# A change to a kernel

A Trainium2 kernel in raw Bass. Each change is traced through the code before it is run; then its result is given, and at the end why.

## The inputs

From the reference program:

~~~python
D_MODEL = 1024
BATCH = 1
SEQ = 128
DEPTH = 2
DEC_BATCH = 1
DEC_SEQ = 512
PAST_LEN = 128
GRID_W = 64
HEAD_DIM = 64
NA_HEADS = 8
NA_WIN_R = 8
NA_WIN_C = 16
GQA_HEADS = 8
GQA_KV_HEADS = 2
BRANCH_W = 512
N_BRANCH = 4
CONV_K = 3
POOL_WINDOWS = (2, 4, 8, 16)
POOL_GROUPS = 4
POOL_GW = BRANCH_W // POOL_GROUPS
N_EXPERTS = 16
EXPERT_FF = 1024
EC_CAPACITY = 2
Q_BLOCK = 128
ROPE_THETA = 10000.0
LN_EPS = 1e-6
RMS_EPS = 1e-6
N_MOD = 6
ADA_INIT = 0.5
DEEPNORM_ALPHA = (2 * DEPTH) ** 0.25
DEEPNORM_BETA = (8 * DEPTH) ** -0.25
NA_W = NA_HEADS * HEAD_DIM
GQA_QW = GQA_HEADS * HEAD_DIM
GQA_KW = GQA_KV_HEADS * HEAD_DIM
IN_SIZES = (NA_W, NA_W, NA_W, GQA_QW, GQA_KW, GQA_KW, BRANCH_W, BRANCH_W, BRANCH_W, BRANCH_W, N_BRANCH * D_MODEL)
IN_OFFSETS = tuple(int(v) for v in np.cumsum(IN_SIZES)[:-1])
IN_W = int(sum(IN_SIZES))
kernel_name = "hybrid_diffusion_gated_branch_trunk_step"
~~~

The reference program's inputs, by name, type and shape:

~~~text
x_prompt: float32 [1, 128, 1024]
x_sample: float32 [1, 512, 1024]
cache_na_k: float32 [1, 2, 128, 8, 64]
cache_na_v: float32 [1, 2, 128, 8, 64]
cache_gqa_k: float32 [1, 2, 128, 2, 64]
cache_gqa_v: float32 [1, 2, 128, 2, 64]
c: float32 [1, 1024]
c_ctx: float32 [1024]
w_ada: float32 [2, 1024, 6144]
b_ada: float32 [2, 6144]
w_in: float32 [2, 1024, 8448]
na_rpb: float32 [2, 8, 15, 31]
qn_g: float32 [2, 64]
kn_g: float32 [2, 64]
conv_w: float32 [2, 3, 512]
conv_b: float32 [2, 512]
pool_w: float32 [2, 4, 128, 128]
pool_scale: float32 [2, 512]
w_branch: float32 [2, 4, 512, 1024]
w_out: float32 [2, 1024, 1024]
ln1_g: float32 [2, 1024]
ln1_b: float32 [2, 1024]
ln2_g: float32 [2, 1024]
ln2_b: float32 [2, 1024]
w_router: float32 [2, 1024, 16]
w_gate: float32 [2, 16, 1024, 1024]
w_up: float32 [2, 16, 1024, 1024]
w_down: float32 [2, 16, 1024, 1024]
~~~

## The kernel

This version passes the check below. Parts that the changes do not touch are left out, as marked.

~~~python
from contextlib import ExitStack
import numpy as np
import concourse.bass as bass
from concourse import mybir
F32 = mybir.dt.float32
F32R = mybir.dt.float32r
BF16 = mybir.dt.bfloat16
U32 = mybir.dt.uint32
ALU = mybir.AluOpType
ACT = mybir.ActivationFunctionType
AX = mybir.AxisListType
P = 128
BANK = 512
D = 1024
DK = D // P
DEPTH = 2
LAT, CTX, PAST = 512, 128, 128
TOK = LAT + CTX
NT = TOK // P
NLT = LAT // P
HT = TOK // 2
GW = 64
GR = LAT // GW
HD = 64
NH = 8
# ... lines 26 to 29 left out
NE = 16
FF = 1024
FK = FF // P
CAP_L = 2 * LAT // NE
CAP_C = 2 * CTX // NE
CAP = CAP_L + CAP_C
# ... lines 36 to 44 left out
BIAS_W = KC + QC
# ... lines 46 to 51 left out
SLOT = DK * BANK
# ... lines 53 to 58 left out
SLOTS += [("wo", 0), ("wo", 1)]
# ... lines 60 to 66 left out
def slot_of(key):
    s = SLOTS.index(key)
# ... lines 69 to 74 left out
PRODUCT_NO = {key: n for n, key in enumerate(PRODUCTS)}
# ... lines 76 to 79 left out
def slot_key(key):
    kind, g = key
# ... lines 82 to 91 left out
def build_program(nc, x_sample, x_prompt, cna_k, cna_v, cg_k, cg_v, cond, small, w_ada, w_main, w_gkv,
# ... lines 93 to 95 left out
    with ExitStack() as ctx:
# ... lines 97 to 114 left out
        rope = sb("rope", [P, NLT, 2, HD])
        corr = sb("corr", [P, 4, 16])
        gate_cols = sb("gate_cols", [P, 32])[:, :]
        eps = sb("eps", [P, 1])
# ... lines 119 to 121 left out
        router = sb("router", [P, DK, NE])
# ... lines 123 to 129 left out
        mv = sb("mv", [P, 2, NT, 2])
        std = sb("std", [P, 2, NT])
        rstd = sb("rstd", [P, 2, NT])
        lg = sb("lg", [P, NT, 4 + NE])
        aff = sb("aff", [P, NT, NE])
        rsum = aff[:, :, :].rearrange("p a b -> p (a b)")[:, 0:NATT]
        vals = sb("vals", [NE, CAP])
        idx_u = sb("idx_u", [NE, CAP], U32)
        idx_f = sb("idx_f", [NE, CAP])
        idx_t = sb("idx_t", [CAP, NE + 1], U32)
        g_t = sb("g_t", [CAP, NE + 1])
        idx_cur = sb("idx_cur", [CAP, 2], U32)
        g_cur = sb("g_cur", [CAP, 2])
        class Carve:
            def __init__(self, arena, size):
                self.arena, self.size, self.at = arena, size, 0
            def take(self, *dims):
                n = int(np.prod(dims))
                a = self.arena[:, self.at:self.at + n]
                self.at += n
                assert self.at <= self.size, (self.at, self.size)
# ... lines 151 to 157 left out
        bias_at = c.at
        bias = c.take(NH, GR, BIAS_W)
        vwin_at = c.at
# ... lines 161 to 173 left out
        merged = c.take(DK, TOK)
        sg = c.take(2, TOK)
        prod = c.take(2, TOK)
        br_high_at = c.at
        c.take(BK, TOK)
        br_high = shared_r[:, br_high_at:c.at].rearrange("p (a b) -> p a b", a=BK)
        lnb = shared[:, c.at:c.at + D]
        L_high_at = c.at
# ... lines 182 to 184 left out
        affT = sg.rearrange("p a b -> p (a b)")[0:NE, 0:TOK]
# ... lines 186 to 193 left out
        hid_at = m.at
# ... lines 195 to 209 left out
        adarow = work[0:2, 0:2 * BANK].rearrange("p (a b) -> p a b", a=2)
# ... lines 211 to 216 left out
        vstage = br[:, 3].rearrange("p a b -> p (a b)")[:, 0:NLT * BW].rearrange("p (t n) -> p t n", t=NLT)
# ... lines 218 to 220 left out
        x1 = brf[:, 2048:4096].rearrange("p (a b) -> p a b", a=2)
        xa = brf[:, 4096:6144].rearrange("p (a b) -> p a b", a=2)
# ... lines 223 to 231 left out
        acc = [ctx.enter_context(nc.psum_tensor(f"acc{i}", [P, 2, BANK], F32)) for i in range(4)]
        accf = [a[:, :, :].rearrange("p a b -> p (a b)") for a in acc]
# ... lines 234 to 236 left out
        x1_scr = nc.dram_tensor("x1_scr", [TOK, D], F32, kind="Internal").ap()
        y_acc = nc.dram_tensor("y_acc", [TOK, D], F32, kind="Internal").ap()
        def out_rows(t):
            return y_sample[0, t * P:(t + 1) * P, :] if t < NLT else y_prompt[0, :, :]
# ... lines 241 to 255 left out
        x1_out = [sem(f"x1_out{i}") for i in range(2)]
# ... lines 257 to 327 left out
        y_full = sem("y_full")
        z_free = sem("z_free")
        var_ready = sem("var_ready")
        std1_ready = sem("std1_ready")
        x1_ready = sem("x1_ready")
        xa_ready = sem("xa_ready")
        x1T_full = sem("x1T_full")
        xmT_ready = sem("xmT_ready")
        r_full = sem("r_full")
        negl_ready = sem("negl_ready")
        el_ready = sem("el_ready")
        aff_ready = sem("aff_ready")
        affT_full = sem("affT_full")
        affT_copied = sem("affT_copied")
# ... lines 342 to 369 left out
        def unit(key, semaphore, count):
            freed_by[key] = (semaphore, count)
            plan.append(key)
# ... lines 373 to 396 left out
                unit(("g", t), g_copied, 2 * t + 2)
            for n in STEP_PRODUCTS[t]:
                kind, f = PROJ[n]
                unit(PROJ[n], pool_copied if kind == "pool" else c_copied, f + 1)
            if t >= 1:
                unit(("gt", t - 1), gt_copied, 2 * (t - 1) + 2)
        unit(("gc",), gc_copied, 1)
        for f in range(BK):
            unit(("ch", f), u_ready, f + 1)
            unit(("mix", f), mix_copied, f + 1)
        for f in range(BK):
            unit(("cb", f), conv_ready, f + 1)
        AFTER_ATT = len(plan)
        for g in range(4 * DK):
            unit(("L", g), sig_ready, g + 1)
            unit(("B", g), prod_done, g + 1)
        for t in range(NT + 3):
            if t < NT:
                unit(("y", t), z_free, t + 1)
            if 2 <= t < NT + 2:
                unit(("r", t - 2), el_ready, t - 1)
            if t >= 3:
                unit(("affT", t - 3), affT_copied, t - 2)
            if 1 <= t < NT + 1:
                unit(("x1T", t - 1), xmT_ready, DK * t)
        unit(("sel",), sel_ready, 2)
        at = {key: n for n, key in enumerate(plan)}
        place = [n % 3 if n < AFTER_ATT else (n - AFTER_ATT) % 3 for n in range(len(plan))]
        place[at["cb", 2]], place[at["cb", 3]] = 2, 3
        def last_user(n):
            first = 0 if n < AFTER_ATT else AFTER_ATT
            users = [i for i in range(first, n) if place[i] == place[n]]
            return users[-1] if users else None
        def pair(key):
            return place[at[key]]
        def scores_at(a):
            return accf[(a % 4) // 2][:, (a % 2) * BANK:] if a < NA_UNITS else accf[a % 2]
        def turned_at(a):
            return acc[2][:, a % 2, :] if a < NA_UNITS else accf[2]
        def out_at(block):
            return acc[3][:, block % 2, :]
        def turned_free(a):
            return (pt_copied_act, a + 1) if a < NA_UNITS else (pt_copied_dve, a - NA_UNITS + 1)
        def halves(key):
            return acc[pair(key)][:, :, 0:HT]
        def by_half(a):
            return a.rearrange("p (a b) -> p a b", a=2)
        def released(key):
            kind, n = key
            if kind == "ada":
                return ada_done, n + 1
            if kind == "wo":
                return y_full, NT
            if kind == "gkv":
                return g_full, NT
            return product_done, max(PRODUCT_NO[p] for p in PRODUCTS if slot_key(p) == key) + 1
        def done(n):
            return product_done, n + 1
        def weight_tile(n):
# ... lines 456 to 458 left out
            width = 2 * P if kind == "gkv" else BANK
# ... lines 460 to 478 left out
        def value_tile(a, j):
# ... lines 480 to 484 left out
            tile = NT - 1 if b == NB else j if j < NLT else NT
            return gv[:, tile, g * HD:(g + 1) * HD]
        def bias_of(h, b):
            last = bias[:, h, GR - 1, BIAS_W - 1 - BIAS_AT[b]:BIAS_W - BIAS_AT[b]]
            return bc(last, (-BIAS_W, GR), (-1, KC))
        def group_cols(g):
            return slice(0, LAT) if g == 0 else slice(LAT, TOK)
        with nc.Block() as block:
# ... lines 493 to 502 left out
            def _(dve):
                nc.vector.memset(eps[:], EPS).then_inc(const_ready, 1)
# ... lines 505 to 508 left out
        with nc.Fori(0, DEPTH) as layer:
            with nc.Block() as block:
                @block.sync
                def _(sp):
                    src = {"ada": lambda i: w_ada[layer, i], "gkv": lambda i: w_gkv[layer],
                           "gate": lambda i: w_gate_in[layer, i], "wb": lambda i: w_branch[layer, i],
                           "wo": lambda i: w_out[layer, i]}
# ... lines 516 to 519 left out
                    for n, key in enumerate(SLOTS):
                        r, use = slot_of(key)
                        a = src[key[0]](key[1])
# ... lines 523 to 525 left out
                        if key == ("cb", 0):
                            sp.wait_ge(g_full, NT)
                            for row in range(GR):
                                for rr in range(GR):
                                    a = bias_rows[layer]
                                    sp.dma_start(bias[row:P:GR, :, rr, :],
                                                 bass.AP(a.tensor, a.offset + (row + rr) * 64,
                                                         [[1, QC], [15 * 64, NH], [1, BIAS_W]])).then_inc(bias_in, 16)
                        if n == 0:
                            sp.dma_start(xstage[:, 0:NLT, :], y_sample[0].rearrange("(t p) n -> p t n", p=P))\
                                .then_inc(x_in, 16)
                            sp.dma_start(xstage[:, NLT, :], y_prompt[0]).then_inc(x_in, 16)
# ... lines 538 to 547 left out
                    for n in range(EXP_RING):
                        if n < RING:
                            sp.wait_ge(*released([key for key in SLOTS if slot_of(key)[0] == n][-1]))
# ... lines 551 to 559 left out
                    last = NE // EXPERTS_IN_BODY - 1
# ... lines 561 to 566 left out
                def _(pe):
                    def acquire(key):
                        n = last_user(at[key])
                        if n is not None:
                            pe.wait_ge(*freed_by[plan[n]])
                        return accf[pair(key)]
                    def arrived(key):
                        r, use = slot_of(key)
# ... lines 575 to 579 left out
                    def product(key, rhs, groups=((0, HT), (BANK, HT))):
                        n = PRODUCT_NO[key]
                        pe.wait_ge(w_ready, n + 1)
                        out = acquire(key)
# ... lines 584 to 610 left out
                    for i in range(ADA_SLOTS):
                        w = arrived(("ada", i))
                        out = acquire(("ada", i))
                        for k in range(DK):
                            mm = nc.tensor.matmul(out[0:2, 0:BANK], cvec[:, k, :], w[:, k * BANK:(k + 1) * BANK],
# ... lines 616 to 768 left out
                            product(("L", 0), h_cols)
                        if a >= 0:
                            values(a)
                        if a % NH == 1 and a > NH:
                            turn_block(a // NH - 1)
                    turn_block(NBLK - 1)
                    def branch_cols(n):
                        def rhs(k, i):
                            high, low = br_high[:, k, :], br_r[:, n, k, :]
                            if n == 0:
                                if i == 0:
                                    return tuple(a[:, 0:LAT].rearrange("p (b i r) -> p r b i", b=NB, i=QC)
                                                 for a in (high, low))
                                return high[:, LAT:TOK], low[:, LAT:TOK]
                            return high[:, i * HT:(i + 1) * HT], low[:, i * HT:(i + 1) * HT]
                        return rhs
                    pe.wait_ge(ot_copied, NBLK)
                    pe.wait_ge(*turned_free(NATT - 1))
                    for g in range(4 * DK):
                        n = merge_unit(g)[0]
                        if g:
                            product(("L", g), h_cols)
                        pe.wait_ge(br_ready, BK * (n + 1))
                        if n == 0:
                            product(("B", g), branch_cols(n), ((0, LAT), (LAT, CTX)))
                        else:
                            product(("B", g), branch_cols(n))
# ... lines 796 to 810 stand in the diff
                            for k in range(DK):
                                mm = nc.tensor.matmul(out[:, 0:NE], xmT[:, t % 2, k, :], router[:, k, :],
                                                      start=(k == 0), stop=(k == DK - 1))
                            mm.then_inc(r_full, 1)
                        if t >= 3:
                            pe.wait_ge(aff_ready, t - 2)
                            out = acquire(("affT", t - 3))
                            nc.tensor.transpose(out[0:NE, 0:P], aff[:, t - 3, :], ident[:]).then_inc(affT_full, 1)
                        if 1 <= t < NT + 1:
                            pe.wait_ge(x1_ready, t)
                            out = acquire(("x1T", t - 1))
                            for k in range(DK):
# ... lines 823 to 828 stand in the diff
                    nc.tensor.transpose(out[0:CAP, NE:2 * NE], vals[:, :], ident[0:NE, 0:NE]).then_inc(sel_full, 1)
                    def split_block(i, n):
                        pe.wait_ge(exp_ready, splits(i, n))
                        return exp_high[n % HIGHS], exp_slot_r[n % EXP_RING]
                    def three(out, x_high, x_low, w_high, w_low, start, stop):
                        nc.tensor.matmul(out, x_high, w_high, start=start, stop=False)
                        nc.tensor.matmul(out, x_high, w_low, start=False, stop=False)
                        return nc.tensor.matmul(out, x_low, w_high, start=False, stop=stop)
                    def half_product(i, j, part, pair_no, half):
                        w_high, w_low = split_block(i, PER_EXPERT * j + part)
                        for k in range(DK):
                            rows, cols = slice(k * CAP, (k + 1) * CAP), slice(k * BANK, (k + 1) * BANK)
                            mm = three(acc[pair_no][0:CAP, half, :], xs_high[:, j, rows], xsT_r[:, j, rows],
                                       w_high[:, cols], w_low[:, cols], k == 0, k == DK - 1)
                        mm.then_inc(part_done[part], 1)
                    def down_product(i, j, half):
                        n = PER_EXPERT * j + 4 + half
                        if half == 0:
                            w_high, w_low = split_block(i, n)
                        else:
                            pe.wait_ge(exp_full[n % EXP_RING], arrivals(i, n))
                            w = exp_slot[n % EXP_RING]
                        for c in range(2):
                            for k in range(4):
                                rows = slice(k * CAP, (k + 1) * CAP)
                                cols = slice(k * D + c * BANK, k * D + (c + 1) * BANK)
                                out = acc[2][0:CAP, c, :]
# ... lines 856 to 861 left out
                    def turn_hidden(half):
                        for k in range(4):
                            mm = nc.tensor.transpose(acc[3][:, 0, k * CAP:(k + 1) * CAP],
                                                     hdn[:, half * BANK + k * P:half * BANK + (k + 1) * P],
# ... lines 866 to 874 left out
                    pe.wait_ge(gather_done, layer * (16 * (NE + 1)) + 16)
# ... lines 876 to 878 left out
                    with pe.Fori(0, NE // EXPERTS_IN_BODY) as i:
                        for j in range(EXPERTS_IN_BODY):
# ... lines 881 to 893 left out
                            pe.wait_ge(gather_done, layer * (16 * (NE + 1)) + i * (16 * EXPERTS_IN_BODY) + 16 * (j + 2))
# ... lines 895 to 906 left out
                def _(act):
# ... lines 908 to 925 left out
                    for i in range(ADA_SLOTS):
# ... lines 927 to 929 left out
                        nc.scalar.activation(adarow[:, i % 2, :], accf[pair(("ada", i))][0:2, 0:BANK], copy)\
                            .then_inc(ada_copied, 1)
                        if i == 0:
                            for t in range(NT):
                                act.wait_ge(xt_full, t + 1)
                                nc.scalar.activation(hT[:, :, t * P:(t + 1) * P],
                                                     accf[pair(("xt", t))].rearrange("p (k n) -> p k n", k=DK), copy)\
# ... lines 937 to 944 left out
                    for f in range(BK):
                        high_ahead_of(PRODUCT_NO["q", f])
                        a = acc[pair(("q", f))]
# ... lines 948 to 957 left out
                    nc.scalar.activation(grow[:], accf[pair(("gateT",))][0:32, 0:P], copy).then_inc(gateT_copied, 1)
# ... lines 959 to 963 left out
                    for f in range(BK):
                        high_ahead_of(PRODUCT_NO["v", f])
                        nc.scalar.activation(by_half(vT[:, f, :]), halves(("v", f)), copy).then_inc(vraw_copied, 1)
                        if f == 0:
                            act.wait_ge(kc_full, 1)
                            nc.scalar.activation(na_kT[:, :, TOK:TOK + PAST],
                                                 accf[pair(("kc",))][:, 0:BW].rearrange("p (f n) -> p f n", f=BK), copy)\
                                .then_inc(kc_copied, 1)
                            act.wait_ge(ks_full, 1)
                            nc.scalar.activation(k_state, accf[pair(("ks",))][:, 0:BW], copy).then_inc(ks_copied, 1)
# ... lines 974 to 979 left out
                    for t in range(NT):
                        act.wait_ge(v_full, t + 1)
                        nc.scalar.activation(vstage[:, t, :] if t < NLT else vctx, accf[pair(("vt", t))][:, 0:BW], copy)\
# ... lines 983 to 993 left out
                    for t in range(NT + 1):
                        if t < NT:
                            act.wait_ge(g_full, t + 1)
                            a = accf[pair(("g", t))]
# ... lines 998 to 1002 left out
                            nc.scalar.activation(qk_std[:, t, :], qk_ss[:, t, :], ACT.Sqrt, bias=eps[:, 0:1],
# ... lines 1004 to 1011 left out
                        if t >= 1:
                            act.wait_ge(gt_full, t)
                            a = accf[pair(("gt", t - 1))]
# ... lines 1015 to 1026 left out
                    nc.scalar.activation(gkT[:, :, TOK:TOK + PAST],
                                         accf[pair(("gc",))][:, 0:2 * P].rearrange("p (f n) -> p f n", f=KVH), copy)\
                        .then_inc(gc_copied, 1)
                    act.wait_ge(small_in, 16)
                    for f in range(4):
                        high_weights(PRODUCT_NO["ch", f] + 1)
                        act.wait_ge(mix_full, f + 1)
                        nc.scalar.activation(br[:, 3, f, :], accf[pair(("mix", f))][:, 0:TOK], copy,
                                             scale=smallp[:, 64 + f:65 + f]).then_inc(mix_copied, 1)
                    def load_windows(first):
                        for b in range(first, first + 2):
                            for half in range(2):
                                rows = v_scr.rearrange("(r c) n -> r c n", c=GW)[4 * half:4 * half + 4,
                                                                               KEY_COL[b]:KEY_COL[b] + KC, :]
                                act.dma_start(vwin[:, 2 * b + half, :], rows).then_inc(vwin_in[first // 2], 16)
# ... lines 1042 to 1048 left out
                    def exps(a):
# ... lines 1050 to 1053 left out
                        nc.scalar.activation(probs[:, a % 3, 0:n], scores_at(a)[:, 0:n], ACT.Exp,
                                             bias=negmax[:, a:a + 1], accum_out=sums[:, a:a + 1])\
# ... lines 1056 to 1090 left out
                    def load_ln(n, dst, signal):
                        a = ln_p[layer, n]
                        act.dma_start(dst, bass.AP(a.tensor, a.offset, [[0, P], [1, D]])).then_inc(signal, 16)
                    for g in range(2):
                        act.dma_start(gate1[:, g, :].rearrange("p (k n) -> p k n", k=DK),
                                      bass.AP(gate_scr.tensor, gate_scr.offset + g * P, [[0, P], [2 * P, DK], [1, P]]))\
                            .then_inc(gate1_in, 16)
                    for g in range(4 * DK):
                        if g + 1 < 4 * DK:
                            high_weights(PRODUCT_NO["L", g + 1])
                            high_weights(PRODUCT_NO["B", g + 1])
                        if g and g % DK == 0:
                            act.wait_ge(*done(PRODUCT_NO["B", g - 1]))
                            high_branch(g // DK)
                        act.wait_ge(*done(PRODUCT_NO["L", g]))
                        if g >= 2:
                            act.wait_ge(prod_done, g - 1)
                        nc.scalar.activation(by_half(sg[:, g % 2, :]), halves(("L", g)), ACT.Sigmoid)\
                            .then_inc(sig_ready, 1)
                    def load_x(t):
                        if t >= 2:
                            act.wait_ge(z_free, t - 1)
                        act.dma_start(xin[:, t % 2, :], out_rows(t)).then_inc(xin_in[t % 2], 16)
                    act.wait_ge(prod_done, 4 * DK)
                    act.wait_ge(merged_add, 3 * DK)
                    load_ln(0, lng, ln1_in)
                    load_ln(1, lnb, ln1_in)
# ... lines 1118 to 1133 stand in the diff
                                                 bias=lg[:, t - 2, 1:2], accum_out=lg[:, t - 2, 2:3])\
                                .then_inc(el_ready, 1)
                        if 1 <= t < NT + 1:
                            act.wait_ge(x1T_full, t)
                            if t >= 3:
                                act.wait_ge(r_full, t - 2)
                            g = 0 if t - 1 < NLT else 1
                            for k in range(DK):
                                nc.scalar.activation(xmT[:, (t - 1) % 2, k, :],
# ... lines 1143 to 1148 stand in the diff
                    load_ln(2, lng, ln2_in)
                    load_ln(3, lnb, ln2_in)
                    act.wait_ge(y_full, NT)
                    for g, lo, hi in ((0, 0, CAP_L), (1, CAP_L, CAP)):
                        act.dma_start(gate2[lo:hi, :].rearrange("p (k n) -> p k n", k=DK),
                                      bass.AP(gate_scr.tensor, gate_scr.offset + (16 + g) * P,
                                              [[0, hi - lo], [2 * P, DK], [1, P]])).then_inc(gate2_in, 16)
                    def high_block(i, n, first=False):
                        act.wait_ge(exp_full[n % EXP_RING], arrivals(i, n))
                        if not first:
                            act.wait_ge(*multiplied(i, n - HIGHS))
                        nc.scalar.activation(exp_high[n % HIGHS], exp_slot[n % EXP_RING], copy).then_inc(exp_high_ready, 1)
                    act.wait_ge(*done(len(PRODUCTS) - 1))
                    for p in range(2):
                        act.wait_ge(x1_out[p], 32 * ((NT + 1 - p) // 2))
                    high_block(0, 0, first=True)
                    high_block(0, 1, first=True)
                    def experts_act(i, last):
                        for j in range(EXPERTS_IN_BODY):
                            e1 = i * EXPERTS_IN_BODY + (j + 1)
                            e2 = i * (2 * EXPERTS_IN_BODY) + 2 * (j + 1)
                            n = PER_EXPERT * j
                            def silu(half):
                                cols = slice(half * BANK, (half + 1) * BANK)
                                act.wait_ge((gate0_done, gate1_done)[half], e1)
                                act.wait_ge(hidden_ready, e2 - 1 + half)
                                nc.scalar.activation(act_s[:, cols], acc[0][0:CAP, half, :], ACT.Silu)\
# ... lines 1176 to 1192 left out
                    with act.Fori(0, NE // EXPERTS_IN_BODY - 1) as i:
                        experts_act(i, False)
                    experts_act(NE // EXPERTS_IN_BODY - 1, True)
                    act.wait_ge(scatter_done, layer * (16 * NE) + 16 * NE)
                    for t in range(2):
                        act.dma_start(xin[:, t % 2, :], y_acc[t * P:(t + 1) * P, :]).then_inc(zin_in[t % 2], 16)
                    for t in range(NT):
                        act.wait_ge(var2_ready, t + 1)
                        nc.scalar.activation(std[:, 1, t:t + 1], mv[:, 1, t, 1:2], ACT.Sqrt, bias=eps[:, 0:1])\
                            .then_inc(std2_ready, 1)
                        act.wait_ge(x2_ready, t + 1)
                        act.dma_start(out_rows(t), x1[:, t % 2, :]).then_inc(x2_out[t % 2], 16)
                        if t + 2 < NT:
                            act.dma_start(xin[:, t % 2, :], y_acc[(t + 2) * P:(t + 3) * P, :]).then_inc(zin_in[t % 2], 16)
# ... lines 1207 to 1209 left out
                def _(dve):
                    v = nc.vector
                    chained = [0]
                    def link(ins):
                        chained[0] += 1
                        ins.then_inc(dve_step, 1)
                        dve.wait_ge(dve_step, chained[0])
# ... lines 1217 to 1226 left out
                    link(modulation(0, 16, o_bank))
                    link(v.tensor_scalar(mod[:, :, 8:16], mod[:, :, 8:16], 1.0, None, ALU.add))
                    dve.wait_ge(xt_copied, NT)
                    for k in range(DK):
                        for g in range(2):
                            x = hT[:, k, group_cols(g)]
                            v.tensor_scalar(x, x, mod[:, g, 8 + k:9 + k], mod[:, g, k:k + 1], ALU.mult, ALU.add)\
# ... lines 1234 to 1253 left out
                    for t in range(NT):
                        x = gtok[:, t % 2, 0:640]
                        dve.wait_ge(g_copied, 2 * t + 2)
                        link(v.tensor_tensor(t1, x, x, ALU.mult))
                        v.tensor_reduce(qk_ss[:, t, :], t1.rearrange("p (h d) -> p h d", d=HD), AX.X, ALU.add)\
                            .then_inc(ss_ready, 1)
                        dve.wait_ge(std_ready, t + 1)
                        link(v.reciprocal(qk_rstd[:, t, :], qk_std[:, t, :]))
                        xh = x.rearrange("p (h d) -> p h d", d=HD)
                        link(v.tensor_tensor(xh, xh, bc(qk_rstd[:, t, :], (1, 10), (0, HD)), ALU.mult))
                        link(v.tensor_tensor(xh[:, 0:NH, :], xh[:, 0:NH, :], bc(gain[:, 0, :], (0, NH), (1, HD)), ALU.mult))
                        link(v.tensor_tensor(xh[:, NH:10, :], xh[:, NH:10, :], bc(gain[:, 1, :], (0, KVH), (1, HD)), ALU.mult))
                        if t < NLT:
                            link(v.tensor_tensor(t1.rearrange("p (h d) -> p h d", d=HD), xh,
                                                 bc(rope[:, t, 0, :], (0, 10), (1, HD)), ALU.mult))
                            link(v.tensor_tensor(t2.rearrange("p (h d) -> p h d", d=HD), xh,
                                                 bc(rope[:, t, 1, :], (0, 10), (1, HD)), ALU.mult))
                            x4, c4, s4 = (z.rearrange("p (h q n) -> p h q n", h=20, q=2) for z in (x, t1, t2))
                            link(v.tensor_tensor(x4[:, :, 0, :], c4[:, :, 0, :], s4[:, :, 1, :], ALU.subtract))
                            link(v.tensor_tensor(x4[:, :, 1, :], s4[:, :, 0, :], c4[:, :, 1, :], ALU.add))
# ... lines 1274 to 1283 left out
                    for i in range(3):
                        link(v.memset(pu[i], 0.0))
                    def pooling(f, win):
# ... lines 1287 to 1290 left out
                        link(v.tensor_copy(u[:, 8:8 + LAT], br[:, 3, f, 0:LAT]))
                        link(v.tensor_copy(u[:, 24 + LAT:24 + TOK], br[:, 3, f, LAT:TOK]))
                        link(v.tensor_tensor(wa[:, 1:PW], u[:, 0:PW - 1], u[:, 1:PW], ALU.add))
                        cur, other, step, lo = wa, wb, 1, 1
                        while 2 * step < win:
                            lo += step
                            link(v.tensor_tensor(other[:, lo:PW - lo + 1], cur[:, lo - step:PW - lo + 1 - step],
                                                 cur[:, lo + step:PW - lo + 1 + step], ALU.add))
                            cur, other, step = other, cur, 2 * step
                        for at0, n in ((8, LAT), (24 + LAT, CTX)):
                            e = bc(cur[:, at0:at0 + 1], (n - 8, 2), (1, 8))
                            link(v.tensor_tensor(e, e, corr[:, f, :].rearrange("p (a b) -> p a b", a=2), ALU.mult))
                        for at0, n, o in ((8, LAT, 0), (24 + LAT, CTX, LAT)):
                            ins = v.scalar_tensor_tensor(out=br[:, 3, f, o:o + n], in0=cur[:, at0:at0 + n],
                                                         scalar=1.0 / win, in1=u[:, at0:at0 + n],
                                                         op0=ALU.mult, op1=ALU.subtract)
                            if o == 0:
                                link(ins)
                        ins.then_inc(pool_ready, 1)
                    for f, win in enumerate(POOL_WINDOWS):
# ... lines 1311 to 1315 left out
                        v.tensor_tensor(u, halves(("ch", f)), u, ALU.mult).then_inc(u_ready, 1)
                    def conv_product(f):
                        dve.wait_ge(*done(PRODUCT_NO["cb", f]))
                        v.tensor_tensor(by_half(br[:, 2, f, :]), halves(("cb", f)), by_half(conv_y), ALU.mult)\
                            .then_inc(conv_ready, 1)
                    dve.wait_ge(pool_ready, 4)
                    for f in range(BK):
# ... lines 1323 to 1329 left out
                        link(v.tensor_scalar(conv_y, u, tap[1], smallp[:, 60 + f:61 + f], ALU.mult, ALU.add))
                        for lo, hi in ((0, LAT), (LAT, TOK)):
                            link(v.scalar_tensor_tensor(out=conv_y[:, lo + 1:hi], in0=u[:, lo:hi - 1], scalar=tap[0],
                                                        in1=conv_y[:, lo + 1:hi], op0=ALU.mult, op1=ALU.add))
                            link(v.scalar_tensor_tensor(out=conv_y[:, lo:hi - 1], in0=u[:, lo + 1:hi], scalar=tap[2],
                                                        in1=conv_y[:, lo:hi - 1], op0=ALU.mult, op1=ALU.add))
                        if f < BK - 1:
                            conv_product(f)
                    def maxima(a):
# ... lines 1339 to 1342 left out
                        if kind == "na" and b < NB:
# ... lines 1344 to 1346 left out
                            link(v.tensor_tensor(win, win, bias_of(h, b), ALU.add))
                        v.reduce_max(negmax[:, a:a + 1], out[:, 0:n], AX.X, negate=True).then_inc(rowmax_ready, 1)
                    def block_norm(j):
                        dve.wait_ge(pv_done, NH * (j + 1))
                        link(v.reciprocal(rsum[:, NH * j:NH * (j + 1)], sums[:, NH * j:NH * (j + 1)]))
                        if j >= 2:
                            dve.wait_ge(ot_full, j - 1)
                        v.tensor_tensor(otok[:, j % 2, :].rearrange("p (h d) -> p h d", d=HD),
                                        out_at(j).rearrange("p (h d) -> p h d", d=HD),
                                        bc(rsum[:, NH * j:NH * (j + 1)], (1, NH), (0, HD)), ALU.mult)\
# ... lines 1357 to 1381 left out
                    for g in range(4 * DK):
                        if g + 1 < 4 * DK:
                            low_weights(PRODUCT_NO["L", g + 1])
                            low_weights(PRODUCT_NO["B", g + 1])
                        n, _, d = merge_unit(g)
                        if g and g % DK == 0:
                            low_branch(n)
                        a = accf[pair(("B", g))][:, 0:TOK] if n == 0 else halves(("B", g))
                        gates = sg[:, g % 2, :] if n == 0 else by_half(sg[:, g % 2, :])
                        dve.wait_ge(sig_ready, g + 1)
                        dve.wait_ge(*done(PRODUCT_NO["B", g]))
                        if n == 0:
                            v.tensor_tensor(merged[:, d, :], a, gates, ALU.mult).then_inc(prod_done, 1)
                            continue
                        if added:
                            dve.wait_ge(merged_add, added)
                        added += 1
                        v.tensor_tensor(by_half(prod[:, g % 2, :]), a, gates, ALU.mult).then_inc(prod_done, 1)
                        dve.wait_ge(prod_done, g + 1)
                        v.tensor_tensor(merged[:, d, :], merged[:, d, :], prod[:, g % 2, :], ALU.add)\
                            .then_inc(merged_add, 1)
                    def layer_norm(n, t, z, out, var_ready, std_ready, got):
                        for j in range(2):
                            link(v.bn_stats(stats[:, n, t, 6 * j:6 * j + 6], z[:, j * BANK:(j + 1) * BANK]))
                        v.bn_aggr(mv[:, n, t, :], stats[:, n, t, :]).then_inc(var_ready, 1)
                        dve.wait_ge(std_ready, t + 1)
                        link(v.reciprocal(rstd[:, n, t:t + 1], std[:, n, t:t + 1]))
                        link(v.tensor_scalar(z, z, mv[:, n, t, 0:1], rstd[:, n, t:t + 1], ALU.subtract, ALU.mult))
                        link(v.tensor_tensor(z, z, lng, ALU.mult))
# ... lines 1411 to 1417 stand in the diff
                            dve.wait_ge(y_full, t + 1)
                            link(v.tensor_tensor(z, accf[pair(("y", t))], gate1[:, g, :], ALU.mult))
                            dve.wait_ge(xin_in[t % 2], 16 * (t // 2 + 1))
                            v.scalar_tensor_tensor(out=z, in0=xin[:, t % 2, :], scalar=ALPHA, in1=z,
                                                   op0=ALU.mult, op1=ALU.add).then_inc(z_free, 1)
                            dve.wait_ge(z_free, t + 1)
                            if t >= 2:
                                dve.wait_ge(x1T_full, t - 1)
                                dve.wait_ge(x1_out[t % 2], 32 * (t // 2))
                            layer_norm(0, t, z, x1[:, t % 2, :], var_ready, std1_ready, x1_ready)
# ... lines 1428 to 1455 stand in the diff
                    dve.wait_ge(sel_full, 1)
                    a = accf[pair(("sel",))]
                    link(v.tensor_copy(idx_t[:, NE:NE + 1], a[0:CAP, 0:1]))
                    link(v.tensor_copy(g_t[:, NE:NE + 1], a[0:CAP, NE:NE + 1]))
                    v.tensor_copy(idx_t[:, 0:NE], a[0:CAP, 0:NE]).then_inc(sel_ready, 1)
                    v.tensor_copy(g_t[:, 0:NE], a[0:CAP, NE:2 * NE]).then_inc(sel_ready, 1)
                    dve.wait_ge(sel_ready, 2)
                    dve.sem_inc(hidden_ready, 2)
                    dve.sem_inc(ye_ready, 1)
                    def choose(e, j, first):
                        v.tensor_copy(idx_cur[:, j:j + 1], idx_t[:, bass.ds(e, 1)]).then_inc(first, 1)
                        v.tensor_copy(g_cur[:, j:j + 1], g_t[:, bass.ds(e, 1)]).then_inc(sel_cur, 1)
                    def modulate(b, half, sem_, count):
                        x = xsT[:, b, :]
                        def parts(a, base, step):
                            return bc(a[:, base:base + 1], (CAP, 4), (1, step))
                        for vec, op in ((32 + 4 * half, ALU.mult), (24 + 4 * half, ALU.add)):
                            for g, c0, n in ((0, 0, CAP_L), (1, CAP_L, CAP_C)):
                                dst = parts(x, 4 * CAP * half + c0, n)
                                src = parts(acc[3][:, 1, :], c0, n) if op == ALU.mult else dst
                                v.tensor_tensor(dst, src, bc(mod[:, g, vec:vec + 1], (1, 4), (0, n)), op)\
                                    .then_inc(sem_, 1)
                            dve.wait_ge(sem_, count + (2 if op == ALU.mult else 4))
                        cols = slice(4 * CAP * half, 4 * CAP * (half + 1))
                        v.tensor_copy(xs_high[:, b, cols], x[:, cols]).then_inc(sem_, 1)
                        dve.wait_ge(sem_, count + 5)
# ... lines 1482 to 1497 left out
                    def experts_dve(i, last):
                        for j in range(EXPERTS_IN_BODY):
# ... lines 1500 to 1504 left out
                            def hidden(half):
                                cols = slice(half * BANK, (half + 1) * BANK)
                                dve.wait_ge((up0_done, up1_done)[half], e1)
                                dve.wait_ge(silu_done, e2 + 1 + half)
                                v.tensor_tensor(hdn[:, cols], acc[1][0:CAP, half, :], act_s[:, cols], ALU.mult)\
# ... lines 1510 to 1530 left out
                            v.scalar_tensor_tensor(out=ye[:, j, :], in0=accf[2][0:CAP, :], scalar=g_cur[:, j:j + 1],
                                                   in1=gate2, op0=ALU.mult, op1=ALU.mult).then_inc(ye_ready, 1)
                    with dve.Fori(0, NE // EXPERTS_IN_BODY - 1) as i:
                        experts_dve(i, False)
                    experts_dve(NE // EXPERTS_IN_BODY - 1, True)
                    dve.wait_ge(ln2_in, 32)
                    for t in range(NT):
# ... lines 1538 to 1540 left out
                        layer_norm(1, t, xin[:, t % 2, :], x1[:, t % 2, :], var2_ready, std2_ready, x2_ready)
                @block.gpsimd
                def _(pool):
                    pool.sem_inc(ye_free, 2)
                    for p in range(2):
                        pool.wait_ge(x1_out[p], 32 * ((NT + 1 - p) // 2))
                    def gather(j):
                        pool.indirect_dma_start(xs[:, j, :], None, x1_scr,
# ... lines 1549 to 1552 left out
                    with pool.Fori(0, NE // EXPERTS_IN_BODY) as i:
                        for j in range(EXPERTS_IN_BODY):
# ... lines 1555 to 1560 left out
                            pool.indirect_dma_start(y_acc, bass.IndirectOffsetOnAxis(ap=idx_cur[:, j:j + 1], axis=0),
                                                    ye[:, j, :], None, compute_op=ALU.add).then_inc(scatter_done, 16)
                            pool.wait_ge(scatter_done, layer * (16 * NE) + i * (16 * EXPERTS_IN_BODY) + 16 * (j + 1))
                            pool.sem_inc(ye_free, 1)
                    pool.wait_ge(gather_done, layer * (16 * (NE + 1)) + 16 * (NE + 1))
            nc.multi_engine_barrier(nc.engines, sems_to_clear=range(cleared_from.num, cleared_to.num + 1))
def layout(inputs):
    a = {k: np.asarray(v) for k, v in inputs.items()}
# ... lines 1569 to 1576 left out
    gate, up = (blocks(a[n], DK, BANK) for n in ("w_gate", "w_up"))
    down = a["w_down"].reshape(DEPTH, NE, 2, 4, P, D).swapaxes(3, 4).reshape(DEPTH, NE, 2, P, SLOT)
# ... lines 1579 to 1585 left out
    gates = w_in[:, :, offs[-1]:].reshape(L, D, 4, 2, BANK).transpose(0, 3, 2, 1, 4)
    out = {
# ... lines 1588 to 1594 left out
        "w_ada": blocks(a["w_ada"], DK, BANK),
        "w_main": np.stack([blocks(col[n], DK, BANK)[:, 0] for n in MAIN if n != "gkv"], axis=1),
        "w_gkv": blocks(np.concatenate([col["gk"], col["gv"]], axis=-1), DK, 2 * P)[:, 0],
        "w_gate_in": blocks(gates, DK, BANK).reshape(L, 8, P, SLOT),
        "w_branch": blocks(a["w_branch"], BK, BANK).transpose(0, 2, 1, 3, 4).reshape(L, 8, P, BK * BANK),
        "w_out": blocks(a["w_out"], DK, BANK),
        "bias_rows": np.pad(a["na_rpb"], ((0, 0), (0, 0), (0, 0), (QC, QC)))[:, :, ::-1, ::-1],
        "pool_w": a["pool_w"].transpose(0, 2, 1, 3),
        "w_router": a["w_router"].reshape(L, DK, P, NE).transpose(0, 2, 1, 3),
# ... lines 1604 to 1608 left out
    return {k: np.ascontiguousarray(v) for k, v in out.items()}
def shape_constants():
# ... lines 1611 to 1625 left out
    rope = rope.reshape(NLT, P, 2, HD).transpose(1, 0, 2, 3)
# ... lines 1627 to 1637 left out
def kernel(**inputs):
# ... lines 1639 to 1642 left out
    args = {n: nc.dram_tensor(n, a.shape, F32, kind="ExternalInput").ap() for n, a in arrays.items()}
    for n, shape in OUTS.items():
# ... lines 1645 to 1650 left out
~~~

## The check

Each version is built for the chip and then run in the instruction-level simulator with its race detector on. The run must end, and the outputs must be finite and agree with the reference within bounds. A version can fail by a data race, a semaphore race, a deadlock, NaN or inf, wrong values, a read of memory that it has not written, or a refusal by the build. The simulator fills memory that was never written with NaN and refuses most reads of bytes that still belong to an earlier tile. The race detector takes semaphore waits and drains, with what follows from them, as order. Queue order serves between TensorE's matmuls and transposes, except in the row-tile case below; on another engine it does not order a compute instruction's write after an earlier compute instruction's read, whatever the distance. It also counts as data races, when nothing orders them, two engines on one PSUM bank and 32-partition quadrant, reads included; two matmuls from different row tiles of one tiling mode into one bank and quadrant; and two Pool instructions in which different Q7 cores both read or both write the same 16 partitions, the cores being counted from each operand's start partition. A wait on an engine's compute instruction covers its earlier compute instructions. Most reads of SBUF or PSUM bytes last written under another tensor's name are refused, padding included.

## Change 1, to the kernel above

~~~diff
--- before.py
+++ after.py
@@ -796,15 +796,16 @@
                     pe.wait_ge(merged_add, 2 * 4 * 4 - 2 * 4)
                     pe.wait_ge(prod_done, 4 * DK)
                     wo = [arrived(("wo", j)) for j in range(2)]
+                    def half_output(out, t, j):
+                        for k in range(DK):
+                            mm = nc.tensor.matmul(out[:, j * BANK:(j + 1) * BANK], merged[:, k, t * P:(t + 1) * P],
+                                                  wo[j][:, k * BANK:(k + 1) * BANK],
+                                                  start=(k == 0), stop=(k == DK - 1))
+                        return mm
                     for t in range(NT + 3):
                         if t < NT:
                             out = acquire(("y", t))
-                            for j in range(2):
-                                for k in range(DK):
-                                    mm = nc.tensor.matmul(out[:, j * BANK:(j + 1) * BANK], merged[:, k, t * P:(t + 1) * P],
-                                                          wo[j][:, k * BANK:(k + 1) * BANK],
-                                                          start=(k == 0), stop=(k == DK - 1))
-                            mm.then_inc(y_full, 1)
+                            half_output(out, t, 0)
                         if 2 <= t < NT + 2:
                             pe.wait_ge(xmT_ready, DK * (t - 1))
                             out = acquire(("r", t - 2))
@@ -823,6 +824,8 @@
                                 mm = nc.tensor.transpose(out[:, k * P:(k + 1) * P],
                                                          x1[:, (t - 1) % 2, k * P:(k + 1) * P], ident[:])
                             mm.then_inc(x1T_full, 1)
+                        if t < NT:
+                            half_output(accf[pair(("y", t))], t, 1).then_inc(y_full, 1)
                     pe.wait_ge(topk_ready, 1)
                     out = acquire(("sel",))
                     nc.tensor.transpose(out[0:CAP, 0:NE], idx_f[:, :], ident[0:NE, 0:NE])
@@ -1118,16 +1121,6 @@
                     load_x(0)
                     load_x(1)
                     for t in range(NT + 2):
-                        if t < NT:
-                            act.wait_ge(var_ready, t + 1)
-                            nc.scalar.activation(std[:, 0, t:t + 1], mv[:, 0, t, 1:2], ACT.Sqrt, bias=eps[:, 0:1])\
-                                .then_inc(std1_ready, 1)
-                            if t + 2 < NT:
-                                load_x(t + 2)
-                            act.wait_ge(x1_ready, t + 1)
-                            act.dma_start(x1_scr[t * P:(t + 1) * P, :], x1[:, t % 2, :]).then_inc(x1_out[t % 2], 16)
-                            act.wait_ge(xa_ready, t + 1)
-                            act.dma_start(y_acc[t * P:(t + 1) * P, :], xa[:, t % 2, :]).then_inc(x1_out[t % 2], 16)
                         if t >= 2:
                             act.wait_ge(negl_ready, t - 1)
                             nc.scalar.activation(lg[:, t - 2, 4:4 + NE], accf[pair(("r", t - 2))][:, 0:NE], ACT.Exp,
@@ -1143,6 +1136,16 @@
                                                      accf[pair(("x1T", t - 1))][:, k * P:(k + 1) * P], ACT.Identity,
                                                      scale=mod[:, g, 32 + k:33 + k], bias=mod[:, g, 24 + k:25 + k])\
                                     .then_inc(xmT_ready, 1)
+                        if t < NT:
+                            act.wait_ge(var_ready, t + 1)
+                            nc.scalar.activation(std[:, 0, t:t + 1], mv[:, 0, t, 1:2], ACT.Sqrt, bias=eps[:, 0:1])\
+                                .then_inc(std1_ready, 1)
+                            if t + 2 < NT:
+                                load_x(t + 2)
+                            act.wait_ge(x1_ready, t + 1)
+                            act.dma_start(x1_scr[t * P:(t + 1) * P, :], x1[:, t % 2, :]).then_inc(x1_out[t % 2], 16)
+                            act.wait_ge(xa_ready, t + 1)
+                            act.dma_start(y_acc[t * P:(t + 1) * P, :], xa[:, t % 2, :]).then_inc(x1_out[t % 2], 16)
                     act.sem_inc(silu_done, 2)
                     act.sem_inc(hT_copied, 2)
                     act.wait_ge(xa_ready, NT)
@@ -1411,7 +1414,31 @@
                         v.tensor_tensor(out, z, lnb, ALU.add).then_inc(got, 1)
                     dve.wait_ge(ln1_in, 32)
                     dve.wait_ge(gate1_in, 32)
+                    def choice(g, cap, first):
+                        row = affT[:, group_cols(g)]
+                        for r in range(cap // 8):
+                            v8 = vals[:, first + 8 * r:first + 8 * r + 8]
+                            link(v.max(v8, row))
+                            link(v.max_index(idx_u[:, first + 8 * r:first + 8 * r + 8], v8, row))
+                            link(v.match_replace(row, v8, row, -1.0))
                     for t in range(NT + 3):
+                        if 2 <= t < NT + 2:
+                            q = t - 2
+                            a = accf[pair(("r", q))][:, 0:NE]
+                            dve.wait_ge(r_full, q + 1)
+                            v.reduce_max(lg[:, q, 1:2], a, AX.X, negate=True).then_inc(negl_ready, 1)
+                            dve.wait_ge(el_ready, q + 1)
+                            link(v.reciprocal(lg[:, q, 3:4], lg[:, q, 2:3]))
+                            v.tensor_scalar(aff[:, q, :], lg[:, q, 4:4 + NE], lg[:, q, 3:4], None, ALU.mult)\
+                                .then_inc(aff_ready, 1)
+                        if t >= 3:
+                            q = t - 3
+                            dve.wait_ge(affT_full, q + 1)
+                            v.tensor_copy(affT[:, q * P:(q + 1) * P], accf[pair(("affT", q))][0:NE, 0:P])\
+                                .then_inc(affT_copied, 1)
+                            if q == NLT - 1:
+                                dve.wait_ge(affT_copied, NLT)
+                                choice(0, CAP_L, 0)
                         if t < NT:
                             g = 0 if t < NLT else 1
                             z = zt[:, t % 2, :]
@@ -1428,28 +1455,8 @@
                             dve.wait_ge(x1_ready, t + 1)
                             v.tensor_scalar(xa[:, t % 2, :], x1[:, t % 2, :], ALPHA, None, ALU.mult)\
                                 .then_inc(xa_ready, 1)
-                        if 2 <= t < NT + 2:
-                            q = t - 2
-                            a = accf[pair(("r", q))][:, 0:NE]
-                            dve.wait_ge(r_full, q + 1)
-                            v.reduce_max(lg[:, q, 1:2], a, AX.X, negate=True).then_inc(negl_ready, 1)
-                            dve.wait_ge(el_ready, q + 1)
-                            link(v.reciprocal(lg[:, q, 3:4], lg[:, q, 2:3]))
-                            v.tensor_scalar(aff[:, q, :], lg[:, q, 4:4 + NE], lg[:, q, 3:4], None, ALU.mult)\
-                                .then_inc(aff_ready, 1)
-                        if t >= 3:
-                            q = t - 3
-                            dve.wait_ge(affT_full, q + 1)
-                            v.tensor_copy(affT[:, q * P:(q + 1) * P], accf[pair(("affT", q))][0:NE, 0:P])\
-                                .then_inc(affT_copied, 1)
                     dve.wait_ge(affT_copied, NT)
-                    for g, cap, first in ((0, CAP_L, 0), (1, CAP_C, CAP_L)):
-                        row = affT[:, group_cols(g)]
-                        for r in range(cap // 8):
-                            v8 = vals[:, first + 8 * r:first + 8 * r + 8]
-                            link(v.max(v8, row))
-                            link(v.max_index(idx_u[:, first + 8 * r:first + 8 * r + 8], v8, row))
-                            link(v.match_replace(row, v8, row, -1.0))
+                    choice(1, CAP_C, CAP_L)
                     link(v.tensor_copy(idx_f[:, 0:CAP_L], idx_u[:, 0:CAP_L]))
                     v.tensor_scalar(idx_f[:, CAP_L:CAP], idx_u[:, CAP_L:CAP], float(LAT), None, ALU.add)\
                         .then_inc(topk_ready, 1)
~~~

### Trace

1. The hunks, in the diff's order.
   - PE, first part: the `y` product becomes `half_output(out, t, j)`. Only half 0 is issued after `acquire(("y", t))`, and `y_full` no longer rises there.
   - PE, second part: after the `x1T` transposes, `half_output(accf[pair(("y", t))], t, 1).then_inc(y_full, 1)` is added.
   - ACT: the block with `var_ready`, `Sqrt`, `std1_ready`, `load_x`, and the `x1_scr` and `y_acc` DMAs moves behind the `negl_ready`/`Exp` part and the `x1T_full`/`xmT` part. The moved lines are unchanged.
   - DVE: `choice(g, cap, first)` is defined. The router part (`negl_ready`, `aff_ready`) and the `affT` copy move ahead of the `y` part. `choice(0, CAP_L, 0)` runs at q = 3, and `choice(1, CAP_C, CAP_L)` runs after the loop.
   - The unit plan (`unit(("y", t), z_free, t + 1)` and the following lines) is not touched.

2. Half 0 and half 1 as matmuls. Half j writes columns j*512 to (j+1)*512 of a two-bank pair, so each half has its own 2 KiB bank. Each half has its own `start=(k == 0)` and `stop=(k == DK - 1)`. The PSUM page of the Trainium skill gives the clear by a first matmul as the output's bank times the quadrants written, so half 1's start does not disturb half 0. The reads are `merged` and `wo`, both complete before the loop by `merged_add`, `prod_done` and `arrived`. The numbers are unaffected, provided nobody takes the pair between the halves.

3. Which pair does each unit hold? `place` is `(n - AFTER_ATT) % 3` beyond the attention. The L/B loop adds 2 * 32 = 64 units, with offsets 0 to 63. The tail loop then gives these offsets:
   - t=0: y0 = 64 (pair 1).
   - t=1: y1 = 65 (pair 2), x1T0 = 66 (pair 0).
   - t=2: y2 = 67 (pair 1), r0 = 68 (pair 2), x1T1 = 69 (pair 0).
   - t=3: y3 = 70 (pair 1), r1 = 71 (pair 2), affT0 = 72 (pair 0), x1T2 = 73 (pair 1).
   - t=4: y4 = 74 (pair 2), r2 = 75, affT1 = 76, x1T3 = 77 (pair 2).
   The `cb` overrides lie before `AFTER_ATT` and change none of these.

4. First trips. At t=0, PE issues both halves with nothing between them, and `y_full` = 1. DVE forms z, raises `z_free` to 1 and posts `var_ready` 1. ACT has neither the `Exp` nor the `xmT` part at t=0, so it answers with `std1_ready` 1, and `x1_ready` = 1 follows. At t=1, PE issues y1 half 0. `acquire(("x1T", 0))` has offset 63 (B31) as last user, which `prod_done` frees. `x1_ready` >= 1 holds, the transposes run, and half 1 brings `y_full` to 2. ACT does `xmT` for tile 0 and then waits `var_ready` 2, which DVE reaches after `y_full` 2. No cycle exists here.

5. Trip t=2. y2 takes pair 1, last used by y0, with `z_free` >= 1 met. r0 waits `xmT_ready` >= 8, met by ACT at t=1, and takes pair 2 after y1 with `z_free` >= 2, met by DVE at t=1. x1T1 takes pair 0 after x1T0 with `xmT_ready` >= 8. Half 1 of y2 then brings `y_full` to 3. DVE at t=2 first waits `r_full` 1 and `el_ready` 1; ACT serves the latter first in its t=2 body. DVE then passes `y_full` 3, and `z_free` becomes 3. Its `x1T_full` >= 1 and `x1_out[0]` >= 32 waits are served by transposes and DMAs already issued. This trip ends.

6. Trip t=3. y3 half 0: `last_user` of offset 70 is 67 (y2), so PE waits `z_free` >= 3, which is met. r1: offset 71, last user 68 (r0), `el_ready` >= 1, met. affT0: it waits `aff_ready` 1, and its last user is 69 (x1T1), freed at `xmT_ready` 16, which ACT reaches at t=2. The next line is `out = acquire(("x1T", t - 1))` with t - 1 = 2.

7. Can that acquire be satisfied? For offset 73 the earlier users of pair 1 end with offset 70, which is y3. `freed_by[("y", 3)]` is `(z_free, 4)`. The printed increment of `z_free` is the DVE `scalar_tensor_tensor`, once per tile, and its fourth comes after `dve.wait_ge(y_full, t + 1)`, that is `y_full` >= 4. The fourth `y_full` increment sits on half 1 of y3, which PE issues only after the x1T2 transposes. PE thus waits for `z_free` 4, DVE waits for `y_full` 4, and that increment is behind PE's own wait. The cycle closes without any timing condition.

8. Does an unordered count rescue it? `dve.wait_ge(z_free, t + 1)` directly follows each increment, so the count is one per tile. In the old order y3's second half and its `y_full` increment preceded x1T2's acquire, so the same reuse of pair 1 was harmless; three units now fall inside the split product, which with y3 itself makes four units over three pairs.

9. ACT move. At t=3, ACT waits `negl_ready` 2, which DVE gives after `r_full` 2, then `x1T_full` 3, which PE never gives. The `x1_ready` and `x1_out` counts keep their values. This queue is also stuck, as a consequence rather than a separate origin.

10. DVE move and early `choice`. `choice(0, CAP_L, 0)` reads `affT` columns 0 to 511 after `affT_copied` >= 4 and writes `vals` and `idx_u` for the first `CAP_L` = 64 places. Later copies for q = 4 write columns 512 to 639, so they do not meet the replaced row. `max`, `max_index` and `match_replace` are chained by `link`. Each group's columns are complete before its choice. The suspicion of a partial row closes, and this code lies beyond t=3 in any case (q = 3 is t=6).

11. Data conflicts before the stop. In trips 0 to 3 every engine's PSUM read is behind a completion semaphore of the producing unit, and the pairs between the halves of y1 and y2 are different ones (0, and 2 and 0). `xmT[:, 0]` is rewritten at t=3 only after `r_full` >= 1. Nothing unordered is met first.

12. Weighing. The circular wait at t=3 of the first layer is certain on every schedule: PE on `z_free` >= 4, DVE on `y_full` >= 4, ACT on `x1T_full` >= 3. No value, NaN or race fault precedes it. The forecast is a deadlock.

Verdict before the run: it deadlocks (chance of passing: 2 in 100).

### Result

The version deadlocked.

~~~text
DeadlockException: Deadlock detected!
simulate(): machine quiescent with 41 timeline(s) still parked — deadlock:
  core 0 I-10064: parked on SemWait { wait: SyncWait { sync_type: semaphore, id: 195, ant_name: Some("y_full"), wait_mode: sem_ge_imm, wait_value: Some(5), wait_reg: None }, receive_overhead_ns: 0 }
  core 0 I-6434: parked on SemWait { wait: SyncWait { sync_type: semaphore, id: 196, ant_name: Some("z_free"), wait_mode: sem_ge_imm, wait_value: Some(4), wait_reg: None }, receive_overhead_ns: 29 }
  core 0 I-8008: parked on SemWait { wait: SyncWait { sync_type: semaphore, id: 201, ant_name: Some("x1T_full"), wait_mode: sem_ge_imm, wait_value: Some(3), wait_reg: None }, receive_overhead_ns: 4 }
  core 0 I-9410: parked on SemWait { wait: SyncWait { sync_type: semaphore, id: 195, ant_name: Some("y_f
~~~

## Trying a fix

Step 7 found it: `z_free` 4 is the PE at unit x1T 2, `x1T_full` 3 is ACT, the cut `y_full` line likely DVE, and `y_full` 5 likely sync's `released`. x1T 3 repeats it on y4's pair. Idle pair 3 must hold every x1T unit.

~~~diff
--- before.py
+++ after.py
@@ -424,4 +424,6 @@
         place = [n % 3 if n < AFTER_ATT else (n - AFTER_ATT) % 3 for n in range(len(plan))]
         place[at["cb", 2]], place[at["cb", 3]] = 2, 3
+        for t in range(NT):
+            place[at["x1T", t]] = 3
         def last_user(n):
             first = 0 if n < AFTER_ATT else AFTER_ATT
~~~

Each x1T unit now waits only for its predecessor's `xmT_ready`, given by ACT in the trip before. The units between y3's halves take pairs 2, 0, 3; those between y4's take 0, 1, 3. Pair 3's attention reads should lie before `ot_copied` >= `NBLK`, and `xmT_ready` 40 precedes the experts. The risk is an unseen use of pair 3 in left-out lines, or a hidden race from the moved blocks; a pass is likely. Chance of passing: 88 in 100.

The patched version passed the check.

The pass confirms that no x1T unit now waits for its open y pair; the patched version was not run on a chip. It cures the cycle, adds no wait and keeps the whole change. "must hold every x1T unit" is too strong: only x1T2 and x1T3 needed another pair. "Each x1T unit now waits only" misses `x1_ready`, and x1T0 has no predecessor. That pair 3 is idle after attention partly rested on left-out lines.

## Why change 1 failed

The deciding rule is from the code: a unit cannot release its pair before the product that fills it has signalled. Before the change, both halves and the `y_full` increment came before the x1T acquire, so sharing the pair was harmless. A chip would hang too (not run), since the same semaphore waits form the cycle; the hang page of the Trainium skill names unsatisfiable waits as a cause.

The trace in hindsight. Step 7 decided it, on the offsets of step 3, and step 9 rightly took ACT's wait as a consequence. The result settles that trips 0 to 2 pass and t=3 stops. Neither the second clash, x1T3 at 77 with y4 at 74, nor the early `choice` of step 10 was reached in the failing run. Step 6 is inexact in one line: `pe.wait_ge(x1_ready, t)` stands before the x1T acquire; its count of 3 is met in trip 2, so the finding stands. The patched version takes x1T3 off y4's pair and keeps the early `choice`, and it passed.

To carry over. When a change splits a product and issues other units between its parts, recompute which PSUM pair each unit in between acquires, for every trip: none may wait for the release of the pair whose completion signal is still to be issued.
